# A change to a kernel

A Trainium2 kernel in raw Bass. Each change is traced through the code before it is run; then its result is given, and at the end why.

## The inputs

From the reference program:

~~~python
D_MODEL = 1024
BATCH = 1
SEQ = 256
DEPTH = 2
GRID_W = 64
PLE_DIM = 256
N_EVEN = (DEPTH + 1) // 2
N_ODD = DEPTH // 2
EPS = 1e-6
RWKV_HEADS = 8
RWKV_HEAD_DIM = 64
RWKV_WIDTH = RWKV_HEADS * RWKV_HEAD_DIM
DECAY_RANK = 64
ICLR_RANK = 64
GATE_RANK = 128
RWKV_SHIFT_COLS = 3 * RWKV_WIDTH + DECAY_RANK + ICLR_RANK
RWKV_COLS = RWKV_SHIFT_COLS + GATE_RANK
RWKV_GN_EPS = 64e-5
HYENA_WIDTH = D_MODEL - RWKV_WIDTH
HYENA_COLS = 3 * HYENA_WIDTH
SHORT_CONV = 3
FILTER_EMB = 17
FILTER_HIDDEN = 64
DECAY_MIN = math.log(1e-2) / 1.5
DECAY_MAX = math.log(1e-2) / 0.3
IN_COLS = RWKV_COLS + HYENA_COLS
NA_HEADS = 16
NA_HEAD_DIM = D_MODEL // NA_HEADS
NA_WIN_ROWS_MAX = 8
NA_WIN_COLS = 16
D_FF = 2816
FFN_CONV = 3
CTX_LEN = 256
N_MOD = 9
ROPE_THETA = 10000.0
BLOCK_Q = 128
GQA_HEADS = 6
GQA_KV_HEADS = 2
GQA_HEAD_DIM = 64
GQA_Q = GQA_HEADS * GQA_HEAD_DIM
GQA_KV = GQA_KV_HEADS * GQA_HEAD_DIM
GQA_IN = GQA_Q + 2 * GQA_KV
CONV_DIM = 256
CONV_GROUPS = 4
CONV_WIDTH = 3
def setup_inputs(seed=0):
    out = dict(first_inputs(seed))
    for name, value in second_inputs(seed + 1).items():
        if name != "x":
            out[name + "_2"] = value
    return out
def setup_inputs(seed=0):
    import zlib
    import numpy as np
    out = dict(_drawn_inputs(seed))
    spreads = {}
    factors = {'rwkv_w_up': 4.934,
     'rwkv_a0': 4.645,
     'rwkv_k_k': 8.0,
     'rwkv_k_a': 8.0,
     'rwkv_ln_w': 8.0,
     'rwkv_ln_b': 8.0,
     'hy_f_freq': 3.119,
     'na_norm': 8.0,
     'na_q_g': 8.0,
     'na_k_g': 8.0,
     'na_rpb': 4.855,
     'ffn_norm': 3.578,
     'ffn_conv_b': 3.535,
     'ple_norm': 8.0,
     'ctx_2': 5.774,
     'b_mod_2': 3.608,
     'g_norm_2': 8.0,
     'gqa_g_q_2': 64.0,
     'gqa_g_k_2': 64.0,
     'conv_b_2': 64.0,
     'mla_g_cq_2': 64.0,
     'mla_g_ckv_2': 64.0,
     'mla_w_uq_2': 4.699,
     'mla_g_qn_2': 64.0,
     'mla_g_kn_2': 64.0,
     'mla_g_qr_2': 64.0,
     'mla_g_kr_2': 64.0}
    for name, (base, spread) in spreads.items():
        noise = np.random.default_rng([zlib.crc32(name.encode()), seed]).standard_normal(out[name].shape)
        drawn = base * np.exp(spread * noise) if base else spread * noise
        out[name] = __import__('jax').numpy.asarray(drawn.astype(out[name].dtype))
    for name, factor in factors.items():
        out[name] = (out[name] * factor).astype(out[name].dtype)
    return out
~~~

## The kernel

This version passes the check below. Parts that the changes do not touch are left out, as marked.

~~~python
import math
from collections import namedtuple
import numpy as np
import concourse.bass as bass
from concourse import mybir
F32 = mybir.dt.float32
I32 = mybir.dt.int32
ALU = mybir.AluOpType
ACT = mybir.ActivationFunctionType
AX = mybir.AxisListType
D, L, CTX, DEPTH = 1024, 256, 256, 2
T2 = CTX + L
KT = D // 128
# ... lines 14 to 22 left out
FT = D_FF // 128
# ... lines 24 to 35 left out
NAT_LOG = "natural_log_exp_and_others"
# ... lines 37 to 48 left out
class Signal:
    def __init__(self, nc, name, step=1):
        self.name, self.step = name, step
        self.sem = nc.alloc_semaphore(name)
        self.n = self.planned = 0
# ... lines 54 to 56 left out
    def on(self, instruction):
        instruction.then_inc(self.sem, self.step)
        self.n += self.step
# ... lines 60 to 63 left out
def area(t, at, *shape):
    n = int(np.prod(shape))
    assert at + n <= t.shape[1], (at, n, t.shape)
    v = t[:, at:at + n]
    if len(shape) == 2:
        v = v.rearrange("p (a b) -> p a b", a=shape[0])
    elif len(shape) == 3:
        v = v.rearrange("p (a b c) -> p a b c", a=shape[0], b=shape[1])
    elif len(shape) == 4:
        v = v.rearrange("p (a b c d) -> p a b c d", a=shape[0], b=shape[1], c=shape[2])
    return v
def build(nc, ins, out):
    te, ve, ac, gp, sp = nc.tensor, nc.vector, nc.scalar, nc.gpsimd, nc.sync
# ... lines 77 to 82 left out
    slots = [nc.alloc_sbuf_tensor(f"weights{s}", [128, SLOT], F32) for s in range(RING)]
    x = nc.alloc_sbuf_tensor("sb_x", [128, KT, T2], F32)
    xn = nc.alloc_sbuf_tensor("sb_xn", [128, KT * T2], F32)
    big = nc.alloc_sbuf_tensor("sb_big", [128, FT * T2], F32)
    work = nc.alloc_sbuf_tensor("sb_work", [128, 12800], F32)
# ... lines 88 to 94 left out
    quarters = nc.alloc_sbuf_tensor("sb_quarters", [128, 32], F32)
    rope = nc.alloc_sbuf_tensor("sb_rope", [128, 4, T2], F32)
    small = nc.alloc_sbuf_tensor("sb_small", [128, 64], F32)
    rs_buf = nc.alloc_sbuf_tensor("sb_rstd", [128, T2], F32)
# ... lines 99 to 104 left out
        return te.matmul(o, lhsT, rhs, start=start, stop=stop, skip_group_check=True)
# ... lines 106 to 128 left out
    def stream(loads=1, raises=1):
        b = len(last_done)
        reuse = last_done[b - RING] if b >= RING else 0
        done = acc_full.reserve(raises)
        last_done.append(done(raises - 1))
        return Block(b % RING, weights_in[b % RING].reserve(loads)(loads - 1), reuse, [done(i) for i in range(raises)])
    def sync_load(blk, pairs):
        if blk.reuse_at:
            sp.wait_ge(acc_full.sem, blk.reuse_at)
        for dst, src in pairs:
            weights_in[blk.slot].on(sp.dma_start(dst, src))
    def tensor_group(g, rows, ready=None):
        if g.free_at:
            te.wait_ge(acc_free[g.bank].sem, g.free_at)
        for n, (lhsT, rhs) in enumerate(rows):
            if ready is not None:
                sig, value = ready(n)
                te.wait_ge(sig.sem, value)
# ... lines 147 to 154 left out
    def sync_wide(plan, w, kt=KT):
        wv = w.rearrange("(k p) n -> p k n", p=128)
        for blk, at, n in plan:
            dst = slots[blk.slot][:, 0:kt * n].rearrange("p (k n) -> p k n", k=kt)
            sync_load(blk, [(dst, wv[:, :, at:at + n])])
    def x_of(groups):
        return [(acc_free[g.bank], g.freed_at) for g in groups]
    def flat(plan):
        return [g for blk, *_ in plan for g in blk.groups]
    square_v, square_a = signal("squares_by_vector"), signal("squares_by_scalar")
    sq_total, rstd_set = signal("squares_summed"), signal("rstd_set")
# ... lines 166 to 172 stand in the diff
            self.places = self.squares.shape[1]
            self.bank = aux[1] if hooked else aux[0]
            self.halves = [(h, h * CTX, (h + 1) * CTX) for h in (0, 1) if h * CTX >= t0]
            n = self.n = len(self.halves)
            if added:
                by_scalar, self.sums = square_a.reserve(KT), sq_added.reserve(KT - 3)
                self.sq = [(square_a, by_scalar(k)) for k in range(KT)]
            else:
                by_vector, by_scalar = square_v.reserve(4), square_a.reserve(4)
                self.sq = [(square_v, by_vector(k // 2)) if k % 2 else (square_a, by_scalar(k // 2)) for k in range(KT)]
            self.total, self.rstd = sq_total.reserve(3 if added else KT), rstd_set.reserve(1)(0)
            self.total_at = self.total(2 if added else KT - 1)
# ... lines 185 to 191 stand in the diff
        for k in range(1, KT, 2) if not N.added else ():
            ve.wait_ge(N.x_ready[k][0].sem, N.x_ready[k][1])
            square_v.on(ve.tensor_tensor(N.squares[:, k, :], x[:, k, N.t0:T2], x[:, k, N.t0:T2], ALU.mult))
    def vector_norm(N, constants=False):
        vector_squares(N)
        if constants:
# ... lines 198 to 210 stand in the diff
            ac.wait_ge(N.extra[0].sem, N.extra[1])
# ... lines 212 to 231 stand in the diff
            te.wait_ge(sq_added.sem, N.sums(KT - 4))
            sq_total.on(mm(N.bank[:, 0:W], ones[:], rs_buf[:, 0:W], True, False))
        for k in range(KT - 2 if N.added else 0, KT):
            te.wait_ge(N.sq[k][0].sem, N.sq[k][1])
            sq_total.on(mm(N.bank[:, 0:W], ones[:], N.squares[:, k % N.places, :], k == 0, k == KT - 1))
    def scalar_square(N, k):
        if N.extra and k == 0:
            ac.wait_ge(N.extra[0].sem, N.extra[1])
        ac.wait_ge(N.x_ready[k][0].sem, N.x_ready[k][1])
        if k >= N.places:
            ac.wait_ge(sq_added.sem, N.sums(max(0, k - N.places - 1)))
        square_a.on(ac.activation(N.squares[:, k % N.places, :], x[:, k, N.t0:T2], ACT.Square))
    def vector_square_sum(N, k):
        total = rs_buf[:, 0:T2 - N.t0]
# ... lines 246 to 248 left out
        sq_added.on(ve.tensor_tensor(total, N.squares[:, 0, :] if k == 1 else total, N.squares[:, k % N.places, :], ALU.add))
    def tensor_wide(plan, rhs, ready):
        for blk, at, n in plan:
            te.wait_ge(weights_in[blk.slot].sem, blk.arrived_at)
            t = k_tiles(blk.slot, 0, KT, n)
            for i, g in enumerate(blk.groups):
                c = 128 * i
                tensor_group(g, [(t(k, c, min(c + 128, n)), rhs(k)) for k in range(KT)],
                             ready if at == 0 and i == 0 else None)
    def vector_add_back(groups, t0, t1, following):
        for k, g in enumerate(groups):
            if k >= 3:
                vector_square_sum(following, k - 2)
            ve.wait_ge(acc_full.sem, g.done_at)
            acc_free[g.bank].on(ve.tensor_tensor(x[:, k, t0:t1], acc[g.bank][:, 0:t1 - t0], x[:, k, t0:t1], ALU.add))
# ... lines 264 to 379 left out
        for blk, at, n in mix_in:
# ... lines 381 to 548 left out
    SCR = 5120
    r_, k_, v_, kk, t0, t1, dm, di, dd_next = (area(work, SCR + 2 * L * n, 2, L) for n in (2, 5, 8, 4, 6, 7, 0, 1, 3))
# ... lines 551 to 606 left out
    def half(n):
# ... lines 608 to 665 left out
        a_step.on(ac.activation(kk, k_, ACT.Copy, scale=cols("k_k", 1, 0)))
        pd_kksq.on(ac.activation(dd, k_, ACT.Square, scale=cols("k_k", 1, 0)))
        yield
        ac.wait_ge(pd_cum.sem, pd_cum_at(0))
        a_step.on(ac.activation(dm, t1, ACT.Exp, scale=-DECAY_C))
        a_step.on(ac.activation(di, t0, ACT.Exp, scale=DECAY_C))
        pd_set.on(ac.activation(dd_next, t0, ACT.Exp, scale=-DECAY_C))
# ... lines 673 to 675 left out
        pd_unit.on(ac.activation(rho, rho, ACT.Exp, scale=-0.5))
# ... lines 677 to 749 left out
        a_step.on(ac.activation(kk, k_, ACT.Copy, scale=cols("k_k", 1, p)))
        pd_kksq.on(ac.activation(kq, k_, ACT.Square, scale=cols("k_k", 1, p)))
# ... lines 752 to 760 left out
        pd_set.on(ac.activation(dm, t1, ACT.Exp, scale=-DECAY_C))
        yield
        a_step.on(ac.activation(di, t0, ACT.Exp, scale=DECAY_C))
        a_step.on(ac.activation(dd_next, t0, ACT.Exp, scale=-DECAY_C))
# ... lines 765 to 768 left out
        pd_unit.on(ac.activation(t1, t1, ACT.Exp, scale=-0.5))
# ... lines 770 to 1075 left out
    x_ready = [(mo_x, mo_x_at(k // 2)) for k in range(KT)]
# ... lines 1077 to 1110 left out
    def vector_group_norm():
# ... lines 1112 to 1116 left out
        for n in range(4):
            for ct in range(CT):
# ... lines 1119 to 1122 left out
                elif n == 1:
                    ve.wait_ge(v_step.sem, v_step.n - 3)
                    v_step.on(ve.tensor_scalar(y, y, cols("ln_w", 1, ct), cols("ln_b", 1, ct), ALU.mult, ALU.add))
                elif n == 2:
# ... lines 1127 to 1131 left out
    def scalar_group_norm():
# ... lines 1133 to 1135 left out
        for ct in range(CT):
            ac.wait_ge(gn_var.sem, gn_var_at(ct))
            a_step.on(ac.activation(gn_rs[:, ct, :], aux[ct][:, L:2 * L], ACT.Ln, scale=1.0 / HD, bias=gn_eps))
# ... lines 1139 to 1142 left out
    def sync_pairs(plan, w_gate, w_up):
        gv, uv = (w.rearrange("(k p) n -> p k n", p=128) for w in (w_gate, w_up))
        for b, blk in enumerate(plan):
            dst = slots[blk.slot][:, :].rearrange("p (h k n) -> p h k n", h=2, k=KT)
            sync_load(blk, [(dst[:, 0], gv[:, :, b * 256:b * 256 + 256]), (dst[:, 1], uv[:, :, b * 256:b * 256 + 256])])
    def tensor_pairs(plan, xv, ready):
        for b, blk in enumerate(plan):
            te.wait_ge(weights_in[blk.slot].sem, blk.arrived_at)
            t = [k_tiles(blk.slot, 0, KT, 256), k_tiles(blk.slot, 2048, KT, 256)]
            for i, g in enumerate(blk.groups):
                c, h = 128 * (i // 2), i % 2
                tensor_group(g, [(t[h](k, c, c + 128), xv[:, k, :]) for k in range(KT)],
                             ready if b == 0 and i == 0 else None)
    def sync_down(plan, w):
        wv = w.rearrange("(k p) n -> p k n", p=128)
        for b, blk in enumerate(plan):
            sync_load(blk, [(slots[blk.slot][:, 0:FT * 128].rearrange("p (k n) -> p k n", k=FT), wv[:, :, b * 128:b * 128 + 128])])
    hid_set = signal("hidden_tile_set")
    st_p, st_s, st_t = signal("product_done"), signal("weight_sum_set"), signal("activation_sum_set")
    st_u, st_b, st_v, st_d = signal("first_product_copied"), signal("sixth_product_read"), signal("seventh_product_read"), signal("fifth_product_read")
# ... lines 1163 to 1176 stand in the diff
    cond_in, cond_set = signal("row_condition_arrived", 16), signal("row_condition_set")
    rows_in, rows_done = [signal(f"mod_rows_arrived{n}", 16) for n in range(3)], signal("mod_rows_done")
    class ModRows:
        def __init__(self, first, n, cond=row_cond, tiles=row_tile, junk=row_junk):
            self.first, self.n, self.silu_cond, self.tiles, self.junk = first, n, cond, tiles, junk
            self.cond, self.silu = cond_in.reserve(1)(0), cond_set.reserve(1)(0)
            m = len(tiles)
            at = [rows_in[i].reserve(len(range(i, n, m))) for i in range(m)]
            self.arrived = lambda t: (rows_in[t % m], at[t % m](t // m))
            self.done = rows_done.reserve(2 * n)
            self.upto = lambda i: 2 * n * i // ROWS_UNTIL
    def scalar_rows_load(R, t):
        m = len(R.tiles)
        if t >= m:
            ac.wait_ge(rows_done.sem, R.done(2 * (t - m) + 1))
        n0 = 128 * (R.first + t)
        rows_in[t % m].on(ac.dma_start(R.tiles[t % m], ins["w_mod_rows"][n0:n0 + 128, :]))
    def scalar_rows_begin(R):
        cond_in.on(ac.dma_start(R.silu_cond.rearrange("p s k -> p (s k)"), ins["cond_rows"]))
        for t in range(len(R.tiles)):
            scalar_rows_load(R, t)
# ... lines 1198 to 1200 left out
    def vector_row(R, t, s):
        if s == 0:
            if t == 0:
                ve.wait_ge(cond_set.sem, R.silu)
            sig, value = R.arrived(t)
            ve.wait_ge(sig.sem, value)
        else:
            ve.wait_ge(rows_done.sem, R.done(2 * t))
# ... lines 1209 to 1211 left out
    def vector_rows_bias(R):
        ve.wait_ge(rows_done.sem, R.done(2 * R.n - 1))
        m = mod[:, R.first:R.first + R.n, :]
        v_step.on(ve.tensor_tensor(m, m, cols("b_mod", R.n, R.first).unsqueeze(2).to_broadcast([128, R.n, 2]), ALU.add))
    class Fast:
        def __init__(self, t0, up=True, hid_at=None, rows=None):
            self.t0, self.rows = t0, rows
            W = self.W = T2 - t0
            H = self.H = W // 2
            n = self.n = FT + KT // 2
            self.start, self.hid_at = 0 if up else FT, hid_at
            self.banks = [acc_free[b].planned for b in range(4)]
            self.up = [stream(loads=2) for _ in range(FH)] if up else []
            self.down = [stream() for _ in range(KT)]
            self.last_up = last_done[-KT - 1]
            ends = iter(last_done[-KT - len(self.up):])
            self.done = {}
            for i in range(self.start, n):
                for q in FIRST_PRODUCTS if i == 0 else PRODUCTS:
                    if (i < FT and q == 4 and i % 2) or (i >= FT and q in PRODUCTS[-2:]):
                        self.done[i, q] = (acc_full, next(ends))
                    else:
                        self.done[i, q] = (st_p, st_p.reserve(1)(0))
            m = n - self.start
            self.s, self.t = st_s.reserve(4 * m), st_t.reserve(8 if up else 4)
            self.u, self.b, self.v, self.d, self.c12, self.c21 = (s.reserve(m) for s in (st_u, st_b, st_v, st_d, st_c12, st_c21))
            if up:
                self.g1, self.g2, self.hid = st_g1.reserve(FT), st_g2.reserve(FT), st_hid.reserve(2 * FT)
            self.x = st_x.reserve(16)
            self.x_ready = [(st_x, self.x(4 * (k // 2) + (3 if k % 2 else 2))) for k in range(KT)]
            self.xv, self.hv = area(xn, 0, KT, W), area(big, 0, FT, W)
            self.sum_x = [area(work, 1024 * j, 4, H) for j in range(3)]
            self.sum_h = [area(xn, 0, FH, H), area(work, 0, FH, H), area(work, FH * H, FH, H)]
            self.temps = [area(work, 6144 + 512 * j, 2, H) for j in range(4)]
# ... lines 1246 to 1252 left out
        def activations(self, i):
            src, kt = (self.xv, 4) if i < FT else (self.hv, FH)
            return [src[:, kt * h:kt * h + kt, self.H * t:self.H * t + self.H] for h in range(2) for t in range(2)]
# ... lines 1256 to 1259 left out
    def sync_fast(F, w_gate, w_up, w_down):
        if F.up:
            gv, uv = (w.rearrange("(k p) n -> p k n", p=128) for w in (w_gate, w_up))
        for b, blk in enumerate(F.up):
            dst = slots[blk.slot][:, :].rearrange("p (h k n) -> p h k n", h=2, k=KT)
            sync_load(blk, [(dst[:, 0], gv[:, :, b * 256:b * 256 + 256]), (dst[:, 1], uv[:, :, b * 256:b * 256 + 256])])
        sync_down(F.down, w_down)
    def tensor_fast(F, norm_ready=None, following=None):
        for i in range(F.start, F.n):
# ... lines 1269 to 1273 left out
            t1, t2, t4 = F.sum_x if up else F.sum_h
            b11, t3, b21, b22 = F.activations(i)
            kt = 4 if up else FH
            operands = {1: (a11, b11), 2: (a12, b21), 3: (s4, b22), 4: (a22, t4), 5: (s1, t1), 6: (s2, t2), 7: (s3, t3)}
# ... lines 1278 to 1284 stand in the diff
                    for b in range(4):
                        te.wait_ge(acc_free[b].sem, F.banks[b])
                elif q == 1 and not first and i <= FT:
                    te.wait_ge(st_g1.sem, F.g1(i - 1))
                elif q == 1 and not first:
                    te.wait_ge(st_x.sem, F.x(4 * (i - FT - 1) + 2))
                elif q == 2:
                    te.wait_ge(st_u.sem, F.u(j))
                elif q == 3 and not first:
                    te.wait_ge(st_c12.sem, F.c12(j - 1))
                elif q == 4:
                    te.wait_ge(st_v.sem, F.v(j))
                elif q == 5 and not first:
                    te.wait_ge(st_d.sem, F.d(j - 1))
                elif q == 6 and not first:
# ... lines 1300 to 1312 stand in the diff
                        te.wait_ge(sig.sem, value)
                    ins_ = mm(banks[q][:, 0:F.H], lhs[:, k, :], rhs[:, k, :], k == 0 and q not in (2, 4), k == kt - 1)
                F.done[i, q][0].on(ins_)
        if following is not None:
            tensor_norm(following)
# ... lines 1318 to 1335 stand in the diff
                st_g2.on(ac.activation(g2[:, s, :], g2[:, s, :], ACT.Silu))
                ac.wait_ge(F.done[i, 2][0].sem, F.done[i, 2][1])
                st_g1.on(ac.activation(g1[:, s, :], bank_a[:, 0:F.H], ACT.Silu))
                if F.rows and i == 0:
                    scalar_rows_cond(F.rows)
            elif i > FT and following is not None:
                scalar_square(following, 2 * (i - FT) - 2)
                scalar_square(following, 2 * (i - FT) - 1)
        if following is not None:
            scalar_square(following, KT - 2)
            scalar_square(following, KT - 1)
    def vector_weight_sums(F, i, which):
        a11, a12, a21, a22 = F.weights(i)
        s1, s2, s4 = sum_up if i < FT else sum_down
        for n in which:
            if n == 0:
                for blk in F.blocks_of(i):
                    ve.wait_ge(weights_in[blk.slot].sem, blk.arrived_at)
            if i not in (F.start, FT) and n != 2:
# ... lines 1355 to 1361 stand in the diff
    def vector_activation_sums(F, i):
        b11, b12, b21, b22 = F.activations(i)
        t1, t2, t4 = F.sum_x if i < FT else F.sum_h
# ... lines 1365 to 1370 stand in the diff
    def vector_fast(F, gate_of=None, following=None):
        def add_back(k, t, tile):
            xs = x[:, k, F.t0 + F.H * t:F.t0 + F.H * t + F.H]
            if gate_of is None:
                st_x.on(ve.tensor_tensor(xs, tile, xs, ALU.add))
            else:
                st_x.on(ve.scalar_tensor_tensor(xs, tile, gate_of(k, t), xs, ALU.mult, ALU.add))
        for i in range(F.start, F.n):
            s, j, down = i % 2, i - F.start, i - FT
            u, v, g1, g2 = (t[:, s, :] for t in F.temps)
            if i == FT:
                if F.up:
                    ve.wait_ge(st_hid.sem, F.hid(2 * FT - 1))
                else:
                    sig, value = F.hid_at(FT - 1)
                    ve.wait_ge(sig.sem, value)
# ... lines 1387 to 1390 left out
            if early:
                vector_weight_sums(F, i + 1, (0,))
            ve.wait_ge(st_u.sem, F.u(j))
            ve.wait_ge(F.done[i, 6][0].sem, F.done[i, 6][1])
            st_b.on(ve.tensor_tensor(u, u, bank_b[:, 0:F.H], ALU.add))
            if early:
                vector_weight_sums(F, i + 1, (1, 2))
            elif i == FT - 1:
                vector_weight_sums(F, FT, (2, 3))
            ve.wait_ge(st_b.sem, F.b(j))
            ve.wait_ge(F.done[i, 7][0].sem, F.done[i, 7][1])
            st_v.on(ve.tensor_tensor(v, u, bank_c[:, 0:F.H], ALU.add))
            ve.wait_ge(F.done[i, 5][0].sem, F.done[i, 5][1])
            v_step.on(ve.tensor_tensor(g2, u, bank_d[:, 0:F.H], ALU.add))
            ve.wait_ge(st_v.sem, F.v(j))
            st_d.on(ve.tensor_tensor(v, v, bank_d[:, 0:F.H], ALU.add))
            ve.wait_ge(v_step.sem, v_step.n)
            ve.wait_ge(F.done[i, 3][0].sem, F.done[i, 3][1])
            st_c12.on(ve.tensor_tensor(g2, g2, bank_e[:, 0:F.H], ALU.add))
            if early:
                vector_weight_sums(F, i + 1, (3,))
            elif i == 0:
                vector_weight_sums(F, i + 1, (0, 1, 2, 3))
            if F.rows and 1 <= i <= ROWS_UNTIL:
                middle = (F.rows.upto(i - 1) + F.rows.upto(i) + 1) // 2 if i < ROWS_UNTIL else F.rows.upto(i)
                for n in range(F.rows.upto(i - 1), middle):
# ... lines 1417 to 1419 left out
            if i == FT - 2:
                vector_weight_sums(F, FT, (0, 1))
            if down >= 0:
# ... lines 1423 to 1428 left out
                ve.wait_ge(F.done[i, 2][0].sem, F.done[i, 2][1])
# ... lines 1430 to 1436 left out
            ve.wait_ge(F.done[i, 4][0].sem, F.done[i, 4][1])
# ... lines 1438 to 1456 left out
    class ConvFfn:
        def __init__(self, i, x_ready):
            self.i = i
            self.norm = Norm(CTX, xv_l, lambda k, h: cols("ffn_norm", 1, 8 * i + k), x_ready, added=i > 0)
            self.pairs = pair_plan()
            self.groups = [g for blk in self.pairs for g in blk.groups]
            self.mid, self.gelu, hid = mid_tap.reserve(2 * FT), gelu_set.reserve(FT), hid_set.reserve(FT)
            self.hid = hid
            self.fast = Fast(CTX, up=False, hid_at=lambda f: (hid_set, hid(f)))
            self.rows = ModRows(ROWS_CONV * i, ROWS_CONV, conv_cond, conv_tile, conv_junk)
            self.x_ready = self.fast.x_ready
# ... lines 1468 to 1475 left out
    def scalar_conv_ffn(F, following):
# ... lines 1477 to 1479 left out
        sig, value = F.norm.x_ready[KT - 1]
        ac.wait_ge(sig.sem, value)
        scalar_norm(F.norm, lambda: scalar_rows_begin(F.rows))
        scalar_rows_cond(F.rows)
        for n, g in enumerate(F.groups):
            f, half = divmod(n, 2)
# ... lines 1486 to 1489 left out
            if f >= 2:
                ac.wait_ge(hid_set.sem, F.hid(f - 2))
            mid_tap.on(ac.activation(u, acc[g.bank][:, 0:L], ACT.Identity, scale=cols("ffn_cw", 1, 132 * F.i + 44 + t),
                                     bias=cols("ffn_cb", 1, 44 * F.i + t)))
# ... lines 1494 to 1497 left out
    def vector_conv_ffn(F, following):
        vector_norm(F.norm)
        for n, g in enumerate(F.groups):
            f, half = divmod(n, 2)
            t, u, ps = f + half * FT, conv_u[:, f % 2, half, :], acc[g.bank][:, 0:L]
# ... lines 1503 to 1506 left out
            if half:
# ... lines 1508 to 1510 left out
                if f >= FT - 4:
                    vector_weight_sums(F.fast, FT, (f - FT + 4,))
            vector_row(F.rows, f, half)
        vector_rows_bias(F.rows)
        vector_fast(F.fast, following=following)
# ... lines 1516 to 1518 left out
    class Ple:
        def __init__(self, i, x_ready):
            self.i = i
            self.proj = block(KT)
            self.norm = Norm(CTX, xv_l, lambda k, h: cols("ple_norm", 1, 8 * i + k), x_ready, squares=area(big, FT * L, KT, L), hooked=True, added=True)
            self.gate = wide_plan(D)
            self.p = p_in.reserve(1)(0)
            at = x_embedded.reserve(KT)
            self.x_ready = [(x_embedded, at(k)) for k in range(KT)]
    def sync_ple(E):
        dst = slots[E.proj.slot][:, 0:2 * D].rearrange("p (k n) -> p k n", k=2)
        sync_load(E.proj, [(dst, ins["ple_w_proj"][E.i].rearrange("(k p) n -> p k n", p=128))])
# ... lines 1531 to 1534 left out
    def tensor_ple(E):
        te.wait_ge(p_in.sem, E.p)
        te.wait_ge(weights_in[E.proj.slot].sem, E.proj.arrived_at)
        t = k_tiles(E.proj.slot, 0, 2, D)
        for n, g in enumerate(E.proj.groups):
            tensor_group(g, [(t(k, 128 * n, 128 * n + 128), ple_pt[:, k, :]) for k in range(2)])
        tensor_norm(E.norm)
        tensor_wide(E.gate, lambda k: xv_l[:, k, :], E.norm.ready)
    def scalar_ple(E, following):
        for n, g in enumerate(E.proj.groups):
            ac.wait_ge(acc_full.sem, g.done_at)
            acc_free[g.bank].on(ac.copy(ple_proj[:, n, :], acc[g.bank][:, 0:L]))
        scalar_norm(E.norm)
        for n, g in enumerate(flat(E.gate)):
            ac.wait_ge(acc_full.sem, g.done_at)
# ... lines 1550 to 1555 stand in the diff
    def vector_ple(E, following):
        vector_norm(E.norm)
        for n, g in enumerate(flat(E.gate)):
            if n >= 3:
                vector_square_sum(following, n - 2)
# ... lines 1561 to 1564 left out
            x_embedded.on(ve.tensor_tensor(x[:, n, CTX:T2], sg, x[:, n, CTX:T2], ALU.add))
    hn_sq, hn_sum, hn_rstd, hn_scaled = signal("heads_squared"), signal("heads_square_sum"), signal("heads_rstd"), signal("heads_scaled")
    hn_rot, hn_cos, hn_done = signal("heads_rotated"), signal("heads_by_cosine"), signal("heads_done")
    class Heads:
        def __init__(self, items, sq, rs):
            self.items, self.sq, self.rs = items, sq, rs
            n, turned = len(items), [it[4] is not None for it in items]
            self.at = [s.reserve(n) for s in (hn_sq, hn_sum, hn_rstd, hn_scaled)]
            self.rot = [s.reserve(sum(turned)) for s in (hn_rot, hn_cos, hn_done)]
            self.turn_no = [sum(turned[:i]) if turned[i] else None for i in range(n)]
        def done(self, i):
            if self.turn_no[i] is None:
                return hn_scaled, self.at[3](i)
            return hn_done, self.rot[2](self.turn_no[i])
    def head_views(Hn, i):
        raw = Hn.items[i][0]
        s, dk, W = i % 2, raw.shape[0], raw.shape[1]
        return raw, Hn.sq[:, s, :][0:dk], Hn.rs[:, s, :][0:dk], aux[2 + s][0:dk, 0:W], dk, W
    def each(Hn, i):
        return [(j, what) for j, what in ((i - 2, "turn"), (i - 1, "norm"), (i, "square"))
                if 0 <= j < len(Hn.items) and (what != "turn" or Hn.turn_no[j] is not None)]
    def tensor_heads(Hn, i):
        for j, what in each(Hn, i):
            raw, sq, rs, ps, dk, W = head_views(Hn, j)
            _, a, _, blk, rot, _ = Hn.items[j]
            if what == "norm":
                te.wait_ge(hn_sq.sem, Hn.at[0](j))
                if j >= 2:
                    sig, value = Hn.done(j - 2)
                    te.wait_ge(sig.sem, value)
                hn_sum.on(mm(ps[:, a:], blk, sq[:, a:W]))
            elif what == "turn":
                te.wait_ge(hn_scaled.sem, Hn.at[3](j))
                hn_rot.on(mm(ps[:, CTX:], rot[0], raw[:, CTX:]))
    def vector_heads(Hn, i):
        for j, what in each(Hn, i):
            raw, sq, rs, ps, dk, W = head_views(Hn, j)
            _, a, gain, _, rot, ready = Hn.items[j]
            if what == "square":
                ve.wait_ge(ready[0].sem, ready[1])
                if j >= 2:
                    sig, value = Hn.done(j - 2)
                    ve.wait_ge(sig.sem, value)
# ... lines 1608 to 1618 left out
    def scalar_heads(Hn, i):
        for j, what in each(Hn, i):
            raw, sq, rs, ps, dk, W = head_views(Hn, j)
# ... lines 1622 to 1646 left out
    class Neighbours:
        def __init__(self, x_ready):
            self.norm = Norm(CTX, xv_l, lambda k, h: cols("na_norm", 1, k), x_ready, squares=area(big, FT * L, KT, L), added=True)
            self.qk = wide_plan(2 * D)
            groups = flat(self.qk)
            self.heads = Heads([(na_qk[:, n, :], 0, na_qs if n < 8 else cols("na_k_g"), blk64[:], None,
                                 (acc_free[g.bank], g.freed_at)) for n, g in enumerate(groups)], na_sq, na_rs)
            self.v = [block(2) for _ in range(2)]
            self.qh, self.bias = na_qh_set.reserve(KT), na_bias_set.reserve(NA_HEADS)
            n = NA_HEADS
            (self.sc, self.neg, self.exp, self.div, self.turn, self.copy, self.biased) = (
                s.reserve(n) for s in (at_sc, at_neg, at_exp, at_div, at_turn, at_copy, at_bias))
            self.val, self.out = at_val.reserve(n // 2), at_out.reserve(n // 2)
            self.banks = [acc_free[b].planned for b in range(4)]
            self.proj = wide_plan(D)
            self.x_ready = x_of(flat(self.proj))
# ... lines 1663 to 1669 left out
    def gpsimd_neighbours(N):
        for sig, value in N.norm.x_ready:
            gp.wait_ge(sig.sem, value)
# ... lines 1673 to 1679 left out
    def tensor_neighbours(N):
        tensor_norm(N.norm)
        n = 0
        for blk, at, width in N.qk:
# ... lines 1684 to 1697 left out
        def scores(p):
            te.wait_ge(na_qh_set.sem, N.qh(p))
            sig, value = N.heads.done(8 + p)
            te.wait_ge(sig.sem, value)
# ... lines 1702 to 1723 left out
        sig, value = N.heads.done(15)
        te.wait_ge(sig.sem, value)
# ... lines 1726 to 1742 left out
    def scalar_neighbours(N):
        scalar_norm(N.norm)
        groups = flat(N.qk)
        for n, g in enumerate(groups):
# ... lines 1747 to 1750 left out
            if 0 <= p < KT:
                sig, value = N.heads.done(p)
                ac.wait_ge(sig.sem, value)
# ... lines 1754 to 1780 left out
    def vector_neighbours(N):
# ... lines 1782 to 1791 left out
        for j, g in enumerate(N.v[0].groups + N.v[1].groups):
# ... lines 1793 to 1821 left out
        vector_add_back(flat(N.proj), CTX, T2, ffn1.norm)
    gsc = small[:, 32:48].rearrange("p (k s) -> p k s", s=2)
    half_gate = small[:, 48:64].rearrange("p (k s) -> p k s", s=2)
    class HalfFfn:
        def __init__(self, l, j, t0, x_ready, extra=None, squares=None, hooked=False, rows=None):
# ... lines 1827 to 1833 stand in the diff
        g = cols("g_norm", 8, 24 * l + 8 * n)
        ve.wait_ge(v_step.sem, v_step.n)
        v_step.on(ve.scalar_tensor_tensor(gsc, mod[:, m0:m0 + 8, :], 1.0,
                                          g.unsqueeze(2).to_broadcast([128, 8, 2]), ALU.add, ALU.mult))
        ve.wait_ge(v_step.sem, v_step.n)
    def sync_half_ffn(F):
        sync_fast(F.fast, *(ins[n][F.l, F.j] for n in ("ffn_w_gate_2", "ffn_w_up_2", "ffn_w_down_2")))
    def tensor_half_ffn(F, following=None, sums=True):
# ... lines 1842 to 1866 stand in the diff
        for k, g in enumerate(groups):
            if k >= 3:
                vector_square_sum(following, k - 2)
            ve.wait_ge(acc_full.sem, g.done_at)
            for h in ((0, 1) if t0 == 0 else (1,)):
                a, e = CTX * h, CTX * (h + 1)
                (acc_free[g.bank] if h else v_step).on(
                    ve.scalar_tensor_tensor(x[:, k, a:e], acc[g.bank][:, a - t0:e - t0], gate_of(k, h), x[:, k, a:e], ALU.mult, ALU.add))
    mx_q, mx_k = area(big, 0, 9, T2), area(big, 9 * T2, 7, T2)
    mx_vt, mx_sc, mx_lr = area(work, 0, 4, 512), area(work, 2048, 6, T2), area(work, 5120, 5, T2)
    mx_sq, mx_rs = area(work, 7680, 2, T2), area(work, 8704, 2, T2)
    mx_e, mx_st = area(work, 9728, 4, 512), area(work, 11776, 4, 8)
    mx_pt = [area(work, 5120, 4, 512), area(work, 7680, 4, 512), area(big, 16 * T2, 4, 512)]
    mx_o = xv_w
    lat_sqb, lat_rs2 = area(xn, 0, 5, T2), area(xn, 5 * T2, T2)
# ... lines 1882 to 1884 left out
    class Mixing:
        def __init__(self, l, need_ctx, x_ready, hooked=False):
            self.l, self.need_ctx, self.m0 = l, need_ctx, 72 * l + 24
            q0 = self.q0 = 0 if need_ctx else CTX
            m0 = self.m0
            self.norm = Norm(0, xv_w, lambda k, h: gsc[:, k, h:h + 1], x_ready, lambda k, h: mod[:, m0 + k, h:h + 1],
                             squares=hook_sq, hooked=True, added=True)
            self.w_in = wide_plan(IN2 - ROPE) + [(block(2), IN2 - ROPE, ROPE)]
            g = self.groups = flat(self.w_in)
            gqa = (turn64, rope[:, 0, 0:L], rope[:, 1, 0:L])
            mla = (turn32, rope[:, 2, 0:L], rope[:, 3, 0:L])
            free = lambda grp: (acc_free[grp.bank], grp.freed_at)
            self.gqa = Heads([(mx_q[:, t, :], q0, cols("gq", 1, l), blk64[:], gqa, free(g[min(t + 1, 2)])) for t in range(3)]
                             + [(mx_k[:, 0, :], 0, cols("gk", 1, l), blk64[:], gqa, free(g[3]))], mx_sq, mx_rs)
            self.lat_sq, self.lat_sum, self.lat_rstd, self.lat_done = lat_sq.reserve(5), lat_sum.reserve(2), lat_rstd.reserve(2), lat_done.reserve(5)
            self.vturn, self.vset, self.conv = mx_vturn.reserve(1)(0), mx_vset.reserve(1)(0), mx_conv.reserve(2)
            self.uq, self.ukv = block(5), block(3 + 4)
            self.mla = Heads([(mx_k[:, 4, :], 0, cols("g_kr", 1, l), blk32, mla, free(g[17]))]
                             + [(mx_q[:, 3 + j, :], q0, cols("g_qn", 1, l), blk64[:], None, free(self.uq.groups[j])) for j in range(3)]
                             + [(mx_q[:, 6 + j, :], q0, cols("g_qr", 1, l), blk32, mla, free(self.uq.groups[3 + j])) for j in range(2)]
                             + [(mx_k[:, 1 + j, :], 0, cols("g_kn", 1, l), blk64[:], None, free(self.ukv.groups[j])) for j in range(3)],
                             mx_sq, mx_rs)
            self.tiles = ([(0, (0, 1), CTX, 0)] if need_ctx else []) + [(1, (2,), T2, 256), (2, (3,), T2, 384)]
            ng = self.ng = len(self.tiles)
            self.units = [(p, gi, hp) for p in range(6) for gi in range(ng) for hp in range(2)]
            n = self.n = len(self.units)
            self.sc, self.neg, self.exp, self.div, self.turn, self.copy = (
                s.reserve(n) for s in (at_sc, at_neg, at_exp, at_div, at_turn, at_copy))
            self.val, self.out = at_val.reserve(6), at_out.reserve(6)
            self.banks = [acc_free[b].planned for b in range(4)]
            self.proj = [block(4, loads=3) for _ in range(2)]
            self.x_ready = x_of([g for blk in self.proj for g in blk.groups])
# ... lines 1917 to 1947 left out
    def tensor_mixing(M):
        tensor_idle(11)
        n = 0
        for blk, at, width in M.w_in:
# ... lines 1952 to 2014 left out
        def scores_from(u):
# ... lines 2016 to 2018 left out
            for v in units:
                p, gi, hp = M.units[v]
                for sig, value in head_ready(M, 2 * p + hp):
                    te.wait_ge(sig.sem, value)
# ... lines 2023 to 2025 left out
            _, tiles, W, _ = M.tiles[gi]
# ... lines 2027 to 2046 left out
        sig, value = M.mla.done(8)
        te.wait_ge(sig.sem, value)
        for u in range(M.n):
            p, gi, hp = M.units[u]
            _, tiles, W, _ = M.tiles[gi]
# ... lines 2052 to 2065 left out
        ready = lambda k: ((mx_conv, M.conv(1)) if k in (3, 4) else (at_out, M.out(2 * k if k < 3 else 2 * (k - 5) + 1)))
        for b, blk in enumerate(M.proj):
            te.wait_ge(weights_in[blk.slot].sem, blk.arrived_at)
            t = k_tiles(blk.slot, 0, KT, 512)
            for i, g in enumerate(blk.groups):
                order = (3, 4, 0, 5, 1, 6, 2, 7)
                tensor_group(g, [(t(k, 128 * i, 128 * i + 128), rhs(k)) for k in order],
                             (lambda n: ready(order[n])) if b == 0 and i == 0 else None)
    def scalar_mixing(M):
# ... lines 2075 to 2115 left out
        for s in range(M.n + 2):
            if s < M.n:
                p, gi, hp = M.units[s]
                _, tiles, W, _ = M.tiles[gi]
# ... lines 2120 to 2123 left out
                for i in range(len(tiles)):
                    ins_ = ac.activation(mx_e[:, s % 4, W * i:W * i + W], acc[s % 4][:, W * i:W * i + W], ACT.Exp,
                                         bias=mx_st[:, s % 4, 2 + i:3 + i], scale=scale, accum_out=mx_st[:, s % 4, 4 + i:5 + i])
                    (at_exp if i == len(tiles) - 1 else a_step).on(ins_)
            if s >= 2:
                u = s - 2
                p, gi, hp = M.units[u]
                _, tiles, W, at = M.tiles[gi]
# ... lines 2132 to 2141 left out
    def vector_mixing(M, following):
# ... lines 2143 to 2185 left out
        for s in range(M.n + 1):
            if s < M.n:
                p, gi, hp = M.units[s]
                _, tiles, W, _ = M.tiles[gi]
# ... lines 2190 to 2194 left out
            if s:
                u = s - 1
                _, tiles, W, _ = M.tiles[M.units[u][1]]
# ... lines 2198 to 2216 left out
    def sync_program():
        sp.wait_ge(x_in.sem, 16)
        sync_wide(mix_in[0:1], ins["mix_w_in"][0])
        for dst, src in ((feats[0:17], ins["c_feats"]), (fw[0:17, 0, :], ins["hy_f_w1"][0]), (fw[0:64, 1, :], ins["hy_f_w2"][0]),
                         (fw[0:64, 2, :], ins["hy_f_w3"][0]), (w4[0:64], ins["hy_f_w4"][0]), (decay, ins["c_decay"])):
# ... lines 2222 to 2240 left out
        for k in range(KT):
            sp.wait_ge(half11.x_ready[k][0].sem, half11.x_ready[k][1])
            out_done.on(sp.dma_start(ov[:, k, :], x[:, k, CTX:T2]))
        sp.wait_ge(out_done.sem, 16 * KT)
    def gpsimd_program():
# ... lines 2246 to 2249 left out
        gpsimd_ple(ple0, x_ready[0])
        gpsimd_neighbours(near)
        gpsimd_ple(ple1, near.x_ready[0])
# ... lines 2253 to 2273 left out
        tensor_half_ffn(half10, mix1.norm, sums=False)
        tensor_mixing(mix1)
        tensor_half_ffn(half11)
    def scalar_program():
# ... lines 2278 to 2283 stand in the diff
        scalar_gate_input()
        scalar_hyena()
        first = scalar_prepare()
        scalar_lora(first)
# ... lines 2288 to 2296 left out
        scalar_half_ffn(half01, half10.norm, squares=True)
        scalar_half_ffn(half10, mix1.norm)
        scalar_mixing(mix1)
        scalar_half_ffn(half11, squares=True)
    def vector_program():
# ... lines 2302 to 2304 left out
        v_step.on(ve.tensor_reduce(quarters[:], ident[:].rearrange("p (j s) -> p s j", s=32), AX.X, ALU.add))
# ... lines 2306 to 2328 left out
def tables():
# ... lines 2330 to 2349 left out
    for at, n, r0 in ((0, 64, 0), (0, 64, 64), (2, 32, 0), (2, 32, 32), (2, 32, 64), (2, 32, 96)):
        half = n // 2
# ... lines 2352 to 2368 left out
    before, upto = (s < tt).astype(f), (s <= tt).astype(f)
# ... lines 2370 to 2378 left out
    def put(name, v, at=0):
# ... lines 2380 to 2383 left out
    def rows(name, v, at=0, r0=0):
# ... lines 2385 to 2460 left out
~~~

## The check

Each version is built for the chip and then run in the instruction-level simulator with its race detector on. The run must end, and the outputs must be finite and agree with the reference within bounds. A version can fail by a data race, a semaphore race, a deadlock, NaN or inf, wrong values, a read of memory that it has not written, or a refusal by the build. The simulator fills memory that was never written with NaN and refuses most reads of bytes that still belong to an earlier tile. The race detector takes semaphore waits and drains, with what follows from them, as order. Queue order serves between TensorE's matmuls and transposes, except in the row-tile case below; on another engine it does not order a compute instruction's write after an earlier compute instruction's read, whatever the distance. It also counts as data races, when nothing orders them, two engines on one PSUM bank and 32-partition quadrant, reads included; two matmuls from different row tiles of one tiling mode into one bank and quadrant; and two Pool instructions in which different Q7 cores both read or both write the same 16 partitions, the cores being counted from each operand's start partition. A wait on an engine's compute instruction covers its earlier compute instructions. Most reads of SBUF or PSUM bytes last written under another tensor's name are refused, padding included.

## Change 1, to the kernel above

~~~diff
--- before.py
+++ after.py
@@ -166,7 +166,7 @@
     scaled, shifted = signal("x_scaled"), signal("x_shifted")
     sq_added = signal("squares_added")
     class Norm:
-        def __init__(self, t0, dst, gain, x_ready, shift=None, extra=None, squares=None, hooked=False, added=False):
+        def __init__(self, t0, dst, gain, x_ready, shift=None, extra=None, squares=None, hooked=False, added=False, quarters=False):
             self.t0, self.dst, self.gain, self.shift = t0, dst, gain, shift
             self.x_ready, self.extra = x_ready, extra
             self.squares, self.added = dst if squares is None else squares, added
@@ -185,7 +185,13 @@
             self.scaled = scaled.reserve(8 * n)
             last = self.scaled if shift is None else shifted.reserve(8 * n)
             sig = scaled if shift is None else shifted
-            self.ready = lambda k: (sig, last(k * n + n - 1))
+            self.order = [(k, half) for k in range(KT) for half in self.halves]
+            if quarters:
+                self.order = [(4 * q + k, self.halves[t]) for q, t in ((0, 0), (1, 1), (1, 0), (0, 1)) for k in range(4)]
+            at = {(k, half[0]): i for i, (k, half) in enumerate(self.order)}
+            self.quarter_ready = lambda k, t: (sig, last(at[k, t if n > 1 else 1]))
+            self.all_ready = (sig, last(8 * n - 1))
+            self.ready = lambda k: (sig, last(max(at[k, half[0]] for half in self.halves)))
     def vector_squares(N):
         if N.extra:
             ve.wait_ge(N.extra[0].sem, N.extra[1])
@@ -198,13 +204,12 @@
             ve.wait_ge(const_in.sem, 64)
         vector_scaled(N)
     def vector_scaled(N):
+        W = T2 - N.t0
         ve.wait_ge(rstd_set.sem, N.rstd)
-        W = T2 - N.t0
-        for k in range(KT):
-            for h, a, b in N.halves:
-                scaled.on(ve.scalar_tensor_tensor(N.dst[:, k, a - N.t0:b - N.t0], x[:, k, a:b], N.gain(k, h),
-                                                  rs_buf[:, 0:W][:, a - N.t0:b - N.t0], ALU.mult, ALU.mult))
-    def scalar_norm(N, between=None):
+        for k, (h, a, b) in N.order:
+            scaled.on(ve.scalar_tensor_tensor(N.dst[:, k, a - N.t0:b - N.t0], x[:, k, a:b], N.gain(k, h),
+                                              rs_buf[:, 0:W][:, a - N.t0:b - N.t0], ALU.mult, ALU.mult))
+    def scalar_norm(N, between=None, within=None):
         W = T2 - N.t0
         rstd = rs_buf[:, 0:W]
         if N.extra:
@@ -212,20 +217,20 @@
         for k in range(0, KT, 2) if not N.added else ():
             ac.wait_ge(N.x_ready[k][0].sem, N.x_ready[k][1])
             square_a.on(ac.activation(N.squares[:, k, :], x[:, k, N.t0:T2], ACT.Square))
-        if between is not None:
-            between()
-        ac.preload_act_table_set(NAT_LOG)
         ac.wait_ge(sq_total.sem, N.total_at)
         a_step.on(ac.activation(rstd, N.bank[:, 0:W], ACT.Ln, scale=1.0 / D, bias=eps_col))
         ac.wait_ge(a_step.sem, a_step.n)
         rstd_set.on(ac.activation(rstd, rstd, ACT.Exp, scale=-0.5))
+        if between is not None:
+            between()
         if N.shift is None:
             return
-        for k in range(KT):
-            for i, (h, a, b) in enumerate(N.halves):
-                ac.wait_ge(scaled.sem, N.scaled(k * N.n + i))
-                y = N.dst[:, k, a - N.t0:b - N.t0]
-                shifted.on(ac.activation(y, y, ACT.Identity, bias=N.shift(k, h)))
+        for n, (k, (h, a, b)) in enumerate(N.order):
+            if within is not None and 4 * n == 3 * len(N.order):
+                within()
+            ac.wait_ge(scaled.sem, N.scaled(n))
+            y = N.dst[:, k, a - N.t0:b - N.t0]
+            shifted.on(ac.activation(y, y, ACT.Identity, bias=N.shift(k, h)))
     def tensor_norm(N):
         W = T2 - N.t0
         if N.added:
@@ -1163,14 +1168,15 @@
     st_c12, st_c21 = signal("upper_right_set"), signal("lower_left_set")
     st_g1, st_g2, st_hid = signal("left_gate_set"), signal("right_gate_set"), signal("hidden_half_set")
     st_x = signal("x_half_added")
-    PRODUCTS, FIRST_PRODUCTS = (1, 5, 6, 7, 3, 2, 4), (1, 3, 2, 6, 7, 5, 4)
+    PRODUCTS, FIRST_PRODUCTS = (1, 5, 6, 7, 3, 2, 4), (1, 3, 2, 5, 6, 7, 4)
+    SUMS, FIRST_SUMS = {n: n for n in range(4)}, {0: 0, 1: 1, 3: 2, 2: 3}
     SUM_FOR, TERM_FOR = {5: 0, 6: 1, 7: 2, 3: 3}, {5: 0, 6: 1, 7: 2, 4: 3}
     FH = FT // 2
     sum_up = [area(work, 3072 + 512 * n, 4, 128) for n in range(3)]
     sum_down = [area(work, 8192 + FH * 128 * n, FH, 128) for n in range(3)]
     hook_sq = area(xn, FH * L, 2, T2)
     bank_a, bank_b, bank_c, bank_d, bank_e = acc[0], acc[1], acc[2], acc[3], aux[0]
-    row_cond, row_tile = area(work, 8192, 2, D), [area(work, 10240 + D * n, D) for n in range(2)]
+    row_cond, row_tile = area(work, 8192, 2, D), [area(work, at, D) for at in (10240, 11264, 4608)]
     row_junk = area(big, 20 * T2, D)
     conv_cond, conv_tile = area(big, FT * L, 2, D), [area(big, FT * L + 2 * D + D * n, D) for n in range(3)]
     conv_junk = area(work, 3072, D)
@@ -1278,7 +1284,7 @@
             banks = {1: bank_a, 2: bank_a, 3: bank_e, 4: bank_c, 5: bank_d, 6: bank_b, 7: bank_c}
             for q in FIRST_PRODUCTS if i == 0 else PRODUCTS:
                 if q in SUM_FOR:
-                    te.wait_ge(st_s.sem, F.s(4 * j + SUM_FOR[q]))
+                    te.wait_ge(st_s.sem, F.s(4 * j + (SUMS if i else FIRST_SUMS)[SUM_FOR[q]]))
                 if q in TERM_FOR and i in (F.start, FT):
                     te.wait_ge(st_t.sem, F.t((4 if j and i == FT else 0) + TERM_FOR[q]))
                 if q == 1 and first and not up:
@@ -1300,13 +1306,10 @@
                     te.wait_ge(st_b.sem, F.b(j - 1))
                 elif q == 7 and not first:
                     te.wait_ge(st_c21.sem, F.c21(j - 1))
-                if q == 3 and i == 0:
-                    sig, value = norm_ready(KT - 1)
-                    te.wait_ge(sig.sem, value)
                 lhs, rhs = operands[q]
                 for k in range(kt):
-                    if i == 0 and q == 1:
-                        sig, value = norm_ready(k)
+                    if i == 0 and q in (1, 3, 2):
+                        sig, value = norm_ready(k if q == 1 else 4 + k, 1 if q == 3 else 0)
                         te.wait_ge(sig.sem, value)
                     elif i == FT and q == 1:
                         sig, value = (st_hid, F.hid(2 * k + 1)) if F.up else F.hid_at(k)
@@ -1318,18 +1321,24 @@
         else:
             te.wait_ge(st_x.sem, F.x(14))
             te.wait_ge(st_c21.sem, F.c21(F.n - 1 - F.start))
+    def scalar_first_copy(F):
+        ac.wait_ge(F.done[0, 1][0].sem, F.done[0, 1][1])
+        st_u.on(ac.copy(F.temps[0][:, 0, :], bank_a[:, 0:F.H]))
     def scalar_fast(F, following=None):
         u, v, g1, g2 = F.temps
         for i in range(F.start, F.n):
             s, j = i % 2, i - F.start
-            ac.wait_ge(F.done[i, 1][0].sem, F.done[i, 1][1])
-            if j >= 2 and i - 2 < FT:
-                ac.wait_ge(st_hid.sem, F.hid(2 * (i - 2) + 1))
-            elif j >= 2:
-                ac.wait_ge(st_x.sem, F.x(4 * (i - 2 - FT) + 3))
-            st_u.on(ac.copy(u[:, s, :], bank_a[:, 0:F.H]))
+            if i == FT and following is not None:
+                ac.preload_act_table_set(NAT_LOG)
+            if i:
+                ac.wait_ge(F.done[i, 1][0].sem, F.done[i, 1][1])
+                if j >= 2 and i - 2 < FT:
+                    ac.wait_ge(st_hid.sem, F.hid(2 * (i - 2) + 1))
+                elif j >= 2:
+                    ac.wait_ge(st_x.sem, F.x(4 * (i - 2 - FT) + 3))
+                st_u.on(ac.copy(u[:, s, :], bank_a[:, 0:F.H]))
             if F.rows and 2 <= i <= ROWS_UNTIL:
-                for t in range(F.rows.upto(i - 2) // 2 + 2, min(F.rows.upto(i - 1) // 2 + 2, F.rows.n)):
+                for t in range(F.rows.upto(i - 2) // 2 + len(row_tile), min(F.rows.upto(i - 1) // 2 + len(row_tile), F.rows.n)):
                     scalar_rows_load(F.rows, t)
             if i < FT:
                 ac.wait_ge(st_c12.sem, F.c12(j))
@@ -1355,7 +1364,7 @@
                 q = (5, 6, 7, 3)[n]
                 ve.wait_ge(F.done[i - 1, q][0].sem, F.done[i - 1, q][1])
             if n:
-                ve.wait_ge(st_s.sem, F.s(4 * (i - F.start) + n - 1))
+                ve.wait_ge(st_s.sem, F.s(4 * (i - F.start) + (SUMS if i else FIRST_SUMS)[n] - 1))
             to, one, other, op = ((s1, a21, a22, ALU.add), (s2, s1, a11, ALU.subtract),
                                   (a21, a11, a21, ALU.subtract), (s4, a12, s2, ALU.subtract))[n]
             st_s.on(ve.tensor_tensor(to, one, other, op))
@@ -1365,6 +1374,8 @@
         st_t.on(ve.tensor_tensor(t1, b12, b11, ALU.subtract))
         ve.wait_ge(st_t.sem, st_t.n)
         st_t.on(ve.tensor_tensor(t2, b22, t1, ALU.subtract))
+        if i == 0:
+            vector_weight_sums(F, 0, (2,))
         st_t.on(ve.tensor_tensor(b12, b22, b12, ALU.subtract))
         ve.wait_ge(st_t.sem, st_t.n)
         st_t.on(ve.tensor_tensor(t4, b21, t2, ALU.subtract))
@@ -1550,6 +1561,8 @@
             if n >= 4:
                 ac.wait_ge(E.x_ready[n - 4][0].sem, E.x_ready[n - 4][1])
             acc_free[g.bank].on(ac.activation(ple_sg[:, n % 4, :], acc[g.bank][:, 0:L], ACT.Sigmoid))
+            if n == KT - 1:
+                ac.preload_act_table_set(NAT_LOG)
             if n:
                 scalar_square(following, n - 1)
         scalar_square(following, KT - 1)
@@ -1827,7 +1840,7 @@
             self.l, self.j = l, j
             m0 = self.m0 = 72 * l + (0 if j == 0 else 48)
             self.norm = Norm(t0, xv_l if t0 else xv_w, lambda k, h: gsc[:, k, h:h + 1], x_ready, lambda k, h: mod[:, m0 + k, h:h + 1],
-                             extra, squares, hooked, added=True)
+                             extra, squares, hooked, added=True, quarters=t0 == 0)
             self.fast = Fast(t0, rows=rows)
             self.x_ready = self.fast.x_ready
     def vector_scales(l, n, m0):
@@ -1842,25 +1855,24 @@
         if sums:
             tensor_norm(F.norm)
         tensor_idle(11)
-        tensor_fast(F.fast, F.norm.ready, following)
+        tensor_fast(F.fast, F.norm.quarter_ready, following)
     def scalar_half_ffn(F, following=None, squares=False):
-        if F.fast.rows:
-            scalar_rows_begin(F.fast.rows)
         if squares:
             for k in range(KT):
                 scalar_square(F.norm, k)
-        scalar_norm(F.norm)
+        scalar_norm(F.norm, within=lambda: scalar_first_copy(F.fast))
+        if F.fast.rows:
+            scalar_rows_begin(F.fast.rows)
         scalar_fast(F.fast, following)
     def vector_half_ffn(F, following=None):
         vector_squares(F.norm)
         sig, value = F.norm.x_ready[KT - 1]
         ve.wait_ge(sig.sem, value)
-        vector_weight_sums(F.fast, 0, (0, 1, 2, 3))
+        vector_weight_sums(F.fast, 0, (0, 1, 3))
         v_step.on(ve.tensor_scalar(half_gate, mod[:, F.m0 + 16:F.m0 + 24, :], 0.5, None, ALU.mult))
         vector_scales(F.l, 0 if F.j == 0 else 2, F.m0 + 8)
         vector_scaled(F.norm)
-        sig, value = F.norm.ready(KT - 1)
-        ve.wait_ge(sig.sem, value)
+        ve.wait_ge(F.norm.all_ready[0].sem, F.norm.all_ready[1])
         vector_activation_sums(F.fast, 0)
         vector_fast(F.fast, lambda k, t: half_gate[:, k, 1 if F.fast.t0 else t:(1 if F.fast.t0 else t) + 1], following)
     def vector_gated_add(groups, t0, gate_of, following):
@@ -2278,6 +2290,7 @@
         x_in.on(ac.dma_start(x[:, :, CTX:T2], ins["xT"].rearrange("(k p) t -> p k t", p=128)))
         for dst, src in ((col[:], ins["cols"]), (ident[:], ins["c_ident"]), (blk64[:], ins["c_blk64"]), (headm[:], ins["c_headm"])):
             const_in.on(ac.dma_start(dst, src))
+        ac.preload_act_table_set(NAT_LOG)
         scalar_norm(mix_norm)
         ac.wait_ge(const_in.sem, 64)
         scalar_mix_in()
~~~

### Trace

**Step 1. Hunks in order.**
- `Norm` gains `quarters`, plus `order`, `at`, `quarter_ready` and `all_ready`; `ready` becomes a maximum over halves. Signals `scaled` and `shifted`.
- `vector_scaled` walks `N.order`, writing `N.dst` (in `xn`).
- `scalar_norm`: the preload goes, `between` moves behind `rstd_set`, and `within` runs inside the shift loop.
- Constants: `FIRST_PRODUCTS`, `SUMS`/`FIRST_SUMS`, and a third `row_tile` at `work` 4608.
- `tensor_fast`: the `st_s` index, per-tile norm waits for products 1, 3 and 2, and removal of the single wait before product 3.
- `scalar_first_copy` is split out; the row prefetch depth becomes `len(row_tile)`; a preload is added at `i == FT`.
- `vector_weight_sums` index; activation sums insert weight sum 2.
- PLE preload; `quarters=t0 == 0`; the half-FFN functions; a preload at program start.

**Step 2. `order` indices.** For `t0 == 0` there are two halves. The order is (k 0–3, half 0) at 0–3, (k 4–7, half 1) at 4–7, (k 4–7, half 0) at 8–11, (k 0–3, half 1) at 12–15. All 16 pairs occur once, matching `scaled.reserve(8 * n)`. For `t0 = CTX`, `halves` holds only h = 1, so the keys are (k, 1) at index k, and `t if n > 1 else 1` picks key 1. `last(8 * n - 1)` is the final increment. Norms without quarters give k·n + i, the old numbering.

**Step 3. Scale and shift pairing.** Vector increments `scaled` in `N.order`; Scalar waits `N.scaled(n)` over the same `N.order`. Trip 0 touches k 0, half 0 on both; trip 8 touches k 4, half 0 on both; trip 15 touches k 3, half 1 on both. Could scaling overwrite squares still being read, now that k 4–7 are written sooner? `hook_sq` starts at `xn` 2816 and holds 1024 columns, inside k 5–7. All scaling follows `ve.wait_ge(rstd_set.sem, N.rstd)`, which follows `sq_total` from the matmuls that read the squares, and those followed `sq_added`. Order among k is immaterial.

**Step 4. Norm waits against operands.** `activations` lists h outer, t inner, so b11 is k 0–3 left, b21 k 4–7 left, b22 k 4–7 right. Product 1 reads b11 and waits `norm_ready(k, 0)`. Product 3 reads b22 and waits `norm_ready(4 + k, 1)`. Product 2 reads b21 and waits `norm_ready(4 + k, 0)`. With quarters these are indices 0–3, 4–7 and 8–11. With `t0 = CTX` the index is k or 4 + k, and each increment covers all 256 columns, both column halves.

**Step 5. What the removed wait also covered.** It stood before product 3 and waited for the whole norm. Products 5, 6, 7 and 4 read t1, t2, t3, t4, each guarded by `st_t`; Vector makes those only after `ve.wait_ge(F.norm.all_ready...)`. The in-place write `b12 = b22 - b12` touches no tile of products 1–3. Bank `aux[0]`, written by product 3, may be the norm's own bank. Its Ln reader precedes `rstd_set`, hence `scaled` and `shifted`; the first matmul of product 3 waits for `shifted` index 4, so the bank is free.

**Step 6. Does `scalar_first_copy` deadlock?** It runs at n = 12 of 16, or n = 6 of 8. It waits for product 1, which needs `shifted` 0–3, already issued, plus weights, which do not depend on the remaining shifts. Product 2 waits `F.u(0)` from this copy; product 3, ahead of it in TensorE's queue, may need `shifted` 7 when `t0 = CTX`. Scalar proceeds to trips 6 and 7 without waiting on product 3, so no cycle forms. Product 2 cannot touch `bank_a` before the copy, because of its `st_u` wait. `scalar_fast` skips the copy only for `i == 0`; the conv FFN starts at `i = FT` and still copies, so `st_u` counts match.

**Step 7. Early write of `temps[0]`.** The copy writes `work` from 6144, while shifts, scaling and first sums use `xn`, 0–3072 and 3072–4608. Earlier readers on Vector precede the `scaled` increments Scalar has already met; TensorE readers precede product 1.

**Step 8. Weight-sum order.** For i = 0 the increments are n = 0, 1, 3, then 2: indices 0, 1, 2, 3, as `FIRST_SUMS` says. The waits `FIRST_SUMS[n] - 1` give 0 for n = 1, 1 for n = 3, 2 for n = 2. n = 3 reads s2, complete at index 1. n = 2 overwrites a21, read by n = 0 and ordered by index 2. Product 3 waits index 2, product 7 index 3. Sum 2 is issued after t2 and before `b12 = ...`; `st_t` keeps its four increments in order. The wait before t4 uses the live `st_t.n`, which includes t2 and t3.

**Step 9. New product order 5, 6, 7, 4.** `F.done` reserves `st_p` by iterating the same `FIRST_PRODUCTS`, so values follow issue order. Product 4 still waits `F.v(0)`, which needs 6 and 7, both earlier. Product 5 needs sum 0 and t1. Vector's waits on 6, 7, 5, 3 are all satisfiable.

**Step 10. Third row tile.** It occupies 4608–5632. `sum_up` ends at 3072 + 3·512 = 4608; `temps` start at 6144; `sum_x` ends at 3072 at most. `sum_h[2]` is 2816–5632 for H = 256, an overlap. Is its write at `i == FT` ordered behind Vector's row reads? `vector_rows_bias` waits for all `rows_done`, but its call here is left out. The old tiles at 10240–12288 already overlap `sum_down` (8192–12416), written as early as `i == FT - 2`; the order needed there would serve this later write as well.

**Step 11. Row prefetch.** m = 3, and `rows_in` has three signals. At i = 2 the range starts at upto(0)//2 + 3 = 3, after 0, 1, 2 from `scalar_rows_begin`. Successive ranges abut. Tile t waits row 2(t−3)+1, which is below `upto(i - 1)` and so finished by Vector's iteration i − 1. Beginning rows after `scalar_norm` places the DMAs behind more waits; `scalar_rows_cond` still follows, at i = 0. For `half01`, the previous owners of 4608–5632 (`mx_sc`, `mx_lr`, `mx_pt[0]`) were consumed before the end of the projection that feeds its norm.

**Step 12. Activation tables.** Some Ln calls lose their preload. The Trainium skill's ScalarE page says a back-end pass puts a load before every activation that needs one, so placement affects time rather than values. The conv's `between` now follows Exp and precedes the `shift is None` return, so its rows still begin.

**Step 13. Weighing.** The riskiest new access is product 3 reading b22 and writing `aux[0]` before the whole norm has finished; `norm_ready(4 + k, 1)` closes both. Next is the row tile under `sum_h[2]`, whose deciding call is unseen but already demanded earlier by the old tiles. No fault was found; the forecast is a pass.

Verdict before the run: it passes the check (chance of passing: 88 in 100).

### Result

The version passed the check. It also gave the right result on a Trainium2 chip.

## Why change 1 passed

A near version failed with a data race:

~~~text
RaceCondition: Single-core race (core 0)
READ(sb_xn) without proper synchronization with prior op WRITE(sb_xn) which is Activation instruction #1326, but this READ is only synchronized with Activation instructions through #1324.
Prior Instruction I-14691 : ACT Activation wait:S[x_scaled]>=134 out=[dt.float32@sb_xn_set+1280:[[4096, 128], [1, 256]]] in=[dt.float32@sb_xn_set+1280:[[4096, 128], [1, 256]], dt.float32@sb_mod_set+251:[[288, 128], [1, 1]], 1, 0] func=ActivationFunctionType.Identity  update:S[x_shifted]++1
[cut]
~~~

From that version to this one:

~~~diff
--- before.py
+++ after.py
@@ -191,4 +191,5 @@
             at = {(k, half[0]): i for i, (k, half) in enumerate(self.order)}
             self.quarter_ready = lambda k, t: (sig, last(at[k, t if n > 1 else 1]))
+            self.all_ready = (sig, last(8 * n - 1))
             self.ready = lambda k: (sig, last(max(at[k, half[0]] for half in self.halves)))
     def vector_squares(N):
@@ -1872,7 +1873,5 @@
         vector_scales(F.l, 0 if F.j == 0 else 2, F.m0 + 8)
         vector_scaled(F.norm)
-        for t in (0, 1):
-            sig, value = F.norm.quarter_ready(3, t)
-            ve.wait_ge(sig.sem, value)
+        ve.wait_ge(F.norm.all_ready[0].sem, F.norm.all_ready[1])
         vector_activation_sums(F.fast, 0)
         vector_fast(F.fast, lambda k, t: half_gate[:, k, 1 if F.fast.t0 else t:(1 if F.fast.t0 else t) + 1], following)
~~~

The delicate place is the point where Vector builds the activation sums. The change replaced TensorE's one wait for the whole norm, before product 3, by finer ones, but `vector_activation_sums` reads b11, b12, b21 and b22, so all eight k. The line that keeps it right is `ve.wait_ge(F.norm.all_ready[0].sem, F.norm.all_ready[1])`, the last of the 8n increments in either order.

The near version waited on `F.norm.quarter_ready(3, t)` for t = 0 and 1. With two halves, (3, half 1) is index 15 of 16, so the wait covered the norm. With one half, both values of t give key (3, 1), index 3 of 8, so k 4 to 7 were uncovered.

The message fits the second case. Its tile `sb_xn_set+1280` of 256 columns is k = 5, since 5·256 = 1280. Bias column 251 is 2·(120 + 5) + 1, and m0 = 120 is l = 1, j = 1: `half11`. Instruction #1326 is k = 5, and the reader is covered through #1324, k = 3. The reader's name is cut. It is likely Vector's `b22` read for t2, because TensorE's product 3 waits at least index 4 before reading k 4.

The deciding rule, semaphore waits as order, comes from the check's description and the message.

The trace in hindsight. The forecast was right. Step 5 decided it, by quoting `ve.wait_ge(F.norm.all_ready...)` as the guard on t1 to t4; step 2 supplied `last(8 * n - 1)` as the final increment for both one and two halves. Step 13 ranked product 3's read of b22 as riskiest, while the near run failed beside it, at the sums' wait. Steps 10 and 11 rested partly on left-out lines: the call of `vector_rows_bias`, and the mixing code that frees columns 4608 to 5632 for `half01`. The pass settles both for the simulator's race detector, and also the hang question of step 6. The correct chip result is one further run.

To carry over. When a change reorders increments or splits one wait into finer ones, recompute for every shape which increment each remaining wait names. A key that is last with two halves can be the fourth of eight with one, while the reader still needs all eight.
